# A change to a kernel

A Trainium2 kernel in Tile for eight cores. Each change is traced through the code before it is run; then its result is given, and at the end why.

## The inputs

From the reference program:

~~~python
D_MODEL = 1024
BATCH = 1
SEQ = 512
DEPTH = 2
GRID_W = 64
CTX_LEN = 256
HEAD_DIM = 64
NA_HEADS = 8
NA_WIDTH = NA_HEADS * HEAD_DIM
WIN_R = 8
WIN_C = 16
GQA_Q_HEADS = 8
GQA_KV_HEADS = 2
GQA_GROUP = GQA_Q_HEADS // GQA_KV_HEADS
GQA_WIDTH = GQA_Q_HEADS * HEAD_DIM
GQA_KV_WIDTH = GQA_KV_HEADS * HEAD_DIM
Q_BLOCK = 128
ROPE_THETA = 10000.0
ROT_AXIS = HEAD_DIM // 2
EPS = 1e-6
SPLIT_SIZES = (NA_WIDTH, NA_WIDTH, GQA_KV_WIDTH, GQA_KV_WIDTH,
               NA_WIDTH, GQA_WIDTH, NA_WIDTH, GQA_WIDTH, D_MODEL, D_MODEL)
KV_COLS = 2 * NA_WIDTH + 2 * GQA_KV_WIDTH
IN_COLS = sum(SPLIT_SIZES)
kernel_name = "hybrid_na_gqa_prefix_dit"
_drawn_inputs = setup_float32
def setup_float32(seed: int = 0) -> dict:
    key = jax.random.key(0)
    ks = jax.random.split(key, 16)
    f32 = jnp.float32
    nrm = lambda k, shape, s: jax.random.normal(k, shape, f32) * s
    return {
        "x": nrm(ks[0], (BATCH, SEQ, D_MODEL), 1.0),
        "c": nrm(ks[1], (BATCH, D_MODEL), 1.0),
        "ctx": nrm(ks[2], (BATCH, CTX_LEN, D_MODEL), 1.0),
        "c_ctx": nrm(ks[3], (D_MODEL,), 1.0),
        "w_ada": nrm(ks[4], (DEPTH, D_MODEL, 3 * D_MODEL), D_MODEL ** -0.5),
        "b_ada": nrm(ks[5], (DEPTH, 3 * D_MODEL), 0.02),
        "norm_g": 1.0 + nrm(ks[6], (DEPTH, D_MODEL), 0.05),
        "w_in": nrm(ks[7], (DEPTH, D_MODEL, IN_COLS), D_MODEL ** -0.5),
        "q_norm_a": 1.0 + nrm(ks[8], (DEPTH, HEAD_DIM), 0.05),
        "k_norm_a": 1.0 + nrm(ks[9], (DEPTH, HEAD_DIM), 0.05),
        "q_norm_b": 1.0 + nrm(ks[10], (DEPTH, HEAD_DIM), 0.05),
        "k_norm_b": 1.0 + nrm(ks[11], (DEPTH, HEAD_DIM), 0.05),
        "rpb": nrm(ks[12], (DEPTH, NA_HEADS, 2 * WIN_R - 1, 2 * WIN_C - 1), 0.1),
        "w_o_a": nrm(ks[13], (DEPTH, NA_WIDTH, D_MODEL), NA_WIDTH ** -0.5),
        "w_o_b": nrm(ks[14], (DEPTH, GQA_WIDTH, D_MODEL), GQA_WIDTH ** -0.5),
        "w_out": nrm(ks[15], (DEPTH, D_MODEL, D_MODEL), D_MODEL ** -0.5),
    }
def setup_float32(seed=0):
    import zlib
    import numpy as np
    out = dict(_drawn_inputs(seed))
    spreads = {}
    factors = {'b_ada': 3.645,
     'norm_g': 3.98,
     'q_norm_a': 8.0,
     'k_norm_a': 8.0,
     'q_norm_b': 8.0,
     'k_norm_b': 8.0,
     'rpb': 8.0}
    for name, (base, spread) in spreads.items():
        noise = np.random.default_rng([zlib.crc32(name.encode()), seed]).standard_normal(out[name].shape)
        drawn = base * np.exp(spread * noise) if base else spread * noise
        out[name] = __import__('jax').numpy.asarray(drawn.astype(out[name].dtype))
    for name, factor in factors.items():
        out[name] = (out[name] * factor).astype(out[name].dtype)
    return out
def setup_inputs():
    return {k: jnp.asarray(v).astype(jnp.bfloat16) for k, v in setup_float32(0).items()}
~~~

## The kernel

This version passes the check below. Lines that stand in the diff are not repeated here, as marked.

~~~python
import numpy as np
import ml_dtypes
import concourse.tile as tile
import concourse.bass as bass
from concourse import mybir
AF = mybir.ActivationFunctionType
OP = mybir.AluOpType
AX = mybir.AxisListType
BF, F32, F32R, F16 = mybir.dt.bfloat16, mybir.dt.float32, mybir.dt.float32r, mybir.dt.float16
ALL = ("core_a", "core_b", "hbm")
G = [list(range(8))]
SL = [(0, 3), (1, 5), (3, 7), (5, 8)]
XL = [(0, 4), (0, 6), (2, 8), (4, 8)]
XO = [0, 4, 10, 16]
NEG = -1e30
LO, HI, FULL = slice(0, 64), slice(64, 128), slice(0, 128)
def input_shard_spec():
    return {
        "ctx": (None, ALL, None),
        "w_ada": (None, None, ALL),
        "b_ada": (None, ALL),
        "rpb": (None, ALL, None, None),
    }
def _tables():
    cst = np.zeros((128, 512), np.float32)
    cst[:, 0:128] = np.eye(128)
    cst[:, 128:256] = 1.0 / 1024
    cst[0:64, 256:320] = 1.0 / 64
    cst[64:128, 320:384] = 1.0 / 64
    cst[0:64, 384:448] = np.eye(64)
    for h in range(2):
        for a in range(2):
            for j in range(16):
                cst[64 + a * 32 + h * 16 + j, 384 + 64 + h * 32 + a * 16 + j] = 1.0
    cst = cst.astype(ml_dtypes.bfloat16)
    tok = np.arange(512)
    col = (tok // 64) * 8 + tok % 8
    row = (tok % 64) // 8
    inv = 1.0 / (10000.0 ** (np.arange(16, dtype=np.float32) / 16))
    rope = np.zeros((64, 2, 512), np.float32)
    for a, pos in enumerate((row, col)):
        ang = pos[None, :].astype(np.float32) * inv[:, None].astype(np.float32)
        for h in range(2):
            s = slice(h * 32 + a * 16, h * 32 + a * 16 + 16)
            rope[s, 0] = np.cos(ang)
            rope[s, 1] = np.sin(ang) if h == 0 else -np.sin(ang)
    rope = rope.reshape(64, 2, 8, 2, 32).transpose(0, 1, 3, 2, 4).reshape(64, 2, 2, 256)
    p = np.arange(128)
    kc0 = (p // 64) * 8 + p % 8
    mask = np.full((128, 20, 8), NEG, np.float32)
    for kt in range(4):
        for s in range(*XL[kt]):
            qc = s * 8 + np.arange(8)
            cs = np.clip(qc - 8, 0, 48)
            kc = 16 * kt + kc0
            ok = (kc[:, None] >= cs[None]) & (kc[:, None] < cs[None] + 16)
            mask[:, XO[kt] + s - XL[kt][0], :] = np.where(ok, 0.0, NEG)
    return cst, np.ascontiguousarray(rope), mask.reshape(128, 160).astype(ml_dtypes.bfloat16)
def kernel(tc, ins, outs):
    nc = tc.nc
    v, sc, gp, pe = nc.vector, nc.scalar, nc.gpsimd, nc.tensor
    out = outs[0]
    x, c, ctx, c_ctx = ins["x"], ins["c"], ins["ctx"], ins["c_ctx"]
    w_ada, b_ada, norm_g, w_in = ins["w_ada"], ins["b_ada"], ins["norm_g"], ins["w_in"]
    pid = nc.partition_id()
    cst_np, rope_np, mask_np = _tables()
    cst_d = nc.inline_tensor(cst_np, name="cst_d")
    rope_d = nc.inline_tensor(rope_np, name="rope_d")
    mask_d = nc.inline_tensor(mask_np, name="mask_d")
    zero_d = nc.inline_tensor(np.zeros((2, 512), ml_dtypes.bfloat16), name="zero_d")
    rscr = nc.dram_tensor("rscr", (2, 512), BF, kind="Internal")
    escr = nc.dram_tensor("escr", (2, 16, 15, 32), BF, kind="Internal")
    with tc.sbuf_pool(name="sb", bufs=1) as sb, tc.psum_pool(name="psA", bufs=1) as psA, \
            tc.psum_pool(name="psB", bufs=4) as psB, tc.manual_schedule():
        sc.preload_act_table_set("natural_log_exp_and_others")
        def wide(tag):
            return psA.tile([128, 1024], F32, name=tag)
        def bank():
            return psB.tile([128, 512], F32, name="B")
        def T(shape, dt, name):
            return sb.tile(shape, dt, name=name)
        cv2 = T([128, 2, 8], BF, "cv2")
        wada = T([128, 2, 8, 384], BF, "wada")
        wsrc = w_ada.rearrange("l (p k) c -> l p k c", p=128)
        cst = T([128, 512], BF, "cst")
        rows = T([32, 128], BF, "rows")
        rows2 = T([4, 128], BF, "rows2")
        xn = T([64, 1024], BF, "xn")
        cn = T([32, 1024], BF, "cn")
# ... lines 90 to 107 stand in the diff
        WOUT = T([128, 8, 1024], BF, "WOUT")
        COLS = {"k": [(0, 1, 64), (1024, 4, 64)], "q": [(1280, 1, 64), (1792, 1, 64)],
                "v": [(512, 1, 64), (1152, 4, 64)], "z": [(2304, 1, 64), (2816, 1, 64)],
                "g": [(3328, 1, 128), (4352, 1, 128)]}
        def load_win(l, names):
            for nm in names:
                for i, (base, div, n) in enumerate(COLS[nm]):
                    off = (pid // div if div > 1 else pid) * n + base
                    nc.sync.dma_start(out=WC[nm][:, :, i * n:i * n + n],
                                      in_=w_in[l, :, bass.ds(off, n)].rearrange("(k p) c -> p k c", p=128))
        def conv(nm, e):
            if nm in "kq":
                e.tensor_copy(WF[nm][:, :, 0:64], WC[nm][:, :, 0:64])
                for h in range(2):
                    e.tensor_copy(WF[nm][:, :, 64 + 32 * h:96 + 32 * h].rearrange("p k (a j) -> p k a j", a=2),
                                  WC[nm][:, :, 64:128].rearrange("p k (a h j) -> p k h a j", a=2, h=2)[:, :, h])
            else:
                e.tensor_copy(WF[nm][:], WC[nm][:])
        def load_wo(l):
            for i in range(2):
                hs = slice(4 * i, 4 * i + 4)
                nc.sync.dma_start(out=WO[0:64, hs], in_=ins["w_o_a"][l].rearrange("(h p) c -> p h c", p=64)[:, hs])
                nc.sync.dma_start(out=WO[64:128, hs], in_=ins["w_o_b"][l].rearrange("(h p) c -> p h c", p=64)[:, hs])
            for i in range(4):
                hs = slice(2 * i, 2 * i + 2)
                nc.sync.dma_start(out=WOUT[:, hs], in_=ins["w_out"][l].rearrange("(k p) c -> p k c", p=128)[:, hs])
        load_win(0, "kq")
# ... lines 135 to 149 stand in the diff
        XT = T([128, 8, 96], F32, "XT")
        QA, KA, QB, KB = (T([128, 768], F32R, n) for n in ("QA", "KA", "QB", "KB"))
        VA = T([128, 6, 128], F16, "VA")
        VB = T([128, 6, 128], F16, "VB")
        BIAS = T([128, 20, 8, 8], BF, "BIAS")
        MOD = [T([128, 8, 6], F32, f"MOD{l}") for l in range(2)]
        HF = [T([128, 8 * n, 8], F32R, f"HF{n}") for n in (64, 32)]
        AT = [T([128, 8, 96], F16, f"AT{l}") for l in range(2)]
        TG = [T([128, 8, 2, 96], F16, f"TG{l}") for l in range(2)]
# ... lines 159 to 167 stand in the diff
        sqk = [T([128, 512], F32R, f"sqk{i}") for i in range(2)]
        rq = [T([128, 512], F32, f"rq{i}") for i in range(2)]
        nb = [T([128, 512], F32, f"nb{i}") for i in range(2)]
        pt = [T([128, 512], F16, f"pt{i}") for i in range(6)]
# ... lines 172 to 177 stand in the diff
        att = T([128, 768], F16, "att")
        tg = [T([128, 8, 2, n], F16, f"tg{n}") for n in (64, 32)]
        sg = [T([128, 512], F32, f"sg{i}") for i in range(2)]
        t1 = [t[:] for t in sg]
        m1 = [T([128, 4, 96], F16, f"m1{i}") for i in range(2)]
        m2 = [T([128, 4, 96], F16, f"m2{i}") for i in range(2)]
        mg = T([128, 8, 96], F16, "mg")
        xf = T([128, 8, 64], BF, "xf")
        xo = T([128, 512], BF, "xo")
        cs_ = T([128, 2, 8], F32, "cs_")
        ce = T([128, 2, 8], F32, "ce")
        chl = T([128, 4, 8], F16, "chl")
# ... lines 190 to 201 stand in the diff
        gp.memset(zt[:], 1.0)
        gp.tensor_copy(KA[64:65, :], zt[64:65, :])
        gp.tensor_copy(KB[0:1, :], zt[0:1, :])
        shared = [t[:] for t in MOD + HF + AT + TG + [OUT_]]
        with tc.collective(replica_groups=G, shared_outs=shared, sems=20) as cc:
            sems = iter(cc.sems)
            def bcast(dst, src, **kw):
                s = next(sems)
                inc = cc.remote_dma_broadcast_einops(dst, src, remote_sem=s, **kw)
                cc.wait_inc(s, inc, acquire=[dst])
            mods = {}
            def mod_part(l):
                mp = bank()[:, 0:12].rearrange("p (b q) -> p b q", b=3)
                for b in range(3):
                    for k in range(8):
                        pe.matmul(mp[:, b], lhsT=wada[:, l, k, b * 128:b * 128 + 128], rhs=chl[:, :, k],
                                  start=(k == 0), stop=(k == 7))
                mm = T([128, 3, 4], F32, f"mm{l}")
                my = T([128, 3, 2], F32, f"my{l}")
                v.tensor_copy(mm[:], mp)
                v.tensor_tensor(out=my[:], in0=mm[:, :, 0:2], in1=mm[:, :, 2:4], op=OP.add)
                v.tensor_tensor(out=my[:], in0=my[:], in1=vec[:, 16 + 3 * l:19 + 3 * l].unsqueeze(2).to_broadcast([128, 3, 2]), op=OP.add)
                bcast(MOD[l][:], my[:].rearrange("p a b -> p (a b)"), repeat="R p f -> S p R f")
            def mod_use(l):
                md = MOD[l][:].rearrange("p r (b q) -> p (r b) q", q=2)
                gs = T([128, 8, 2], F32, f"gs{l}")
                v.scalar_tensor_tensor(gs[:], md[:, 8:16], 1.0, vec[:, 8 * l:8 * l + 8].unsqueeze(2).to_broadcast([128, 8, 2]), op0=OP.add, op1=OP.mult)
# ... lines 229 to 236 stand in the diff
            pe.matmul(pr[:, 0:4], lhsT=rows2[:], rhs=ident[0:4, 0:4], start=True, stop=True)
            qb_ = T([128, 4], BF, "qb_")
            xps = wide("OA")[:].rearrange("p (b t) -> p b t", b=8)
            for b in range(8):
                pe.matmul(xps[:, b, 0:64], lhsT=xn[:, b * 128:b * 128 + 128], rhs=ident[0:64, 0:64], start=True, stop=True)
# ... lines 242 to 247 stand in the diff
            v.tensor_scalar(qkv[:, 0:2], pr2[:, 0:2], 0.125, None, op0=OP.mult)
            v.tensor_copy(qkv[:, 2:4], pr2[:, 2:4])
            def norm_h(l):
                ms = bank()
                for k in range(8):
                    pe.matmul(ms[:, 0:96], lhsT=on1024, rhs=sq[:, k], start=(k == 0), stop=(k == 7))
                sc.activation(rs[:], ms[:, 0:96], AF.Ln, bias=eps[:])
                sc.activation(rs[:], rs[:], AF.Exp, scale=-0.5)
                for s, n in ((slice(64, 96), 32), (slice(0, 64), 64)):
                    v.tensor_tensor(out=ht[:, :, s], in0=XT[:, :, s], in1=rs[:, s].unsqueeze(1).to_broadcast([128, 8, n]), op=OP.mult)
                if l == 0:
                    mod_use(0)
                sh, gs, gt = mods[l]
                for q, s in ((1, slice(64, 96)), (0, slice(0, 64))):
                    for b in range(8):
                        d = hf[q][:].rearrange("p t b -> p b t")[:, b]
                        if b in (2, 5, 7):
                            sc.activation(d, ht[:, b, s], AF.Identity, scale=gs[:, b, q:q + 1], bias=sh[:, b, q:q + 1])
                        else:
                            v.tensor_scalar(d, ht[:, b, s], gs[:, b, q:q + 1], sh[:, b, q:q + 1], op0=OP.mult, op1=OP.add)
                bcast(hv[1].rearrange("p R t b -> p R (t b)"), hf[1][:].rearrange("p t b -> p (t b)"), repeat="R p f -> S p R f")
                for i in range(2):
                    ts = slice(32 * i, 32 * i + 32)
                    bcast(hv[0][:, :, ts].rearrange("p R t b -> p R (t b)"), hf[0][:, ts].rearrange("p t b -> p (t b)"), repeat="R p f -> S p R f")
            def bias_tables(l):
                for kt in range(4):
                    s0, s1 = SL[kt]
                    o = XO[kt] + s0 - XL[kt][0]
                    n = s1 - s0
                    hi = 32 - (s0 - (2 * kt - 1)) * 8
# ... lines 278 to 298 stand in the diff
                rc = lambda k: HF[1][:, :, k]
                rx = lambda i: (lambda k: hv[0][:, :, 32 * i:32 * i + 32, k])
                rfull = lambda k: HF[0][:, :, k]
                xi = lambda t, i: t.rearrange("p (R t) -> p R t", R=8)
                def kq_bank(rhs, q):
                    ps = bank()
                    px(ps[:, 0:256], "k", rhs)
                    if q:
                        px(ps[:, 256:512], "q", rhs)
                    return ps
                def chain1(ps, n, i):
                    sc.activation(sqk[i % 2][:, 0:n], ps[:, 0:n], AF.Square)
                    ss = bank()
                    pe.matmul(ss[:, 0:n], lhsT=bd64, rhs=sqk[i % 2][:, 0:n], start=True, stop=True)
                    sc.activation(rq[i % 2][:, 0:n], ss[:, 0:n], AF.Ln, bias=eps[:])
                    sc.activation(rq[i % 2][:, 0:n], rq[i % 2][:, 0:n], AF.Exp, scale=-0.5)
                KQ = ((KA, KB, 2 + l, slice(0, 256)), (QA, QB, l, slice(256, 512)))
                def scale(dst, ps, r, cols, gi, part):
                    v.scalar_tensor_tensor(dst, ps[part, cols], qkv[part, gi:gi + 1], r[part, cols], op0=OP.mult, op1=OP.mult)
                def scale3(dst, ps, r, cols, gi, part):
                    v3 = lambda t: t.rearrange("p (R t) -> p R t", R=8)
# ... lines 320 to 333 stand in the diff
                    n2 = nb[i][:].rearrange("p (a t) -> p a t", a=2)
                    cos = lambda s: rope[s, 0, i].unsqueeze(1).to_broadcast([s.stop - s.start, 2, 256])
                    sin = lambda s: rope[s, 1, i].unsqueeze(1).to_broadcast([s.stop - s.start, 2, 256])
                    o2 = lambda t: t.rearrange("p (a t) -> p a t", a=2)
# ... lines 338 to 391 stand in the diff
                    q = QA[0:64, qt * 128:qt * 128 + 128]
                    pe.matmul(ps[:, 0:n], lhsT=q, rhs=KA[0:64, ks[0] * 64:ks[0] * 64 + n], start=True, stop=False)
                    for i, s in enumerate(ks):
                        kt, half = s // 2, s % 2
                        o = XO[kt] + 2 * qt - XL[kt][0]
                        pe.matmul(ps[:, i * 64:i * 64 + 64], lhsT=BIAS[:, o:o + 2].rearrange("p a b c -> p (a b c)"),
# ... lines 398 to 418 stand in the diff
                        ps = bank()
                        q = QB[64:128, t * 128:t * 128 + 128]
                        pe.matmul(ps[:], lhsT=q, rhs=KB[64:128, 0:512], start=True, stop=True)
# ... lines 422 to 429 stand in the diff
                        s0, s1 = SL[kt]
                        o = XO[kt] + s0 - XL[kt][0]
                        probs(i, QA, KA, kt, s0 * 64, s1 * 64, BIAS[:, o:o + s1 - s0].rearrange("p a b c -> p (a b c)"))
                    else:
                        probs(i, QA, KA, kt, 0, 512, None)
                def pva(i):
                    kt = KTS[i]
                    s0, s1 = SL[kt] if kt < 4 else (0, 8)
                    pe.matmul(oa[:, s0 * 64:s1 * 64], lhsT=VA[:, kt], rhs=pt[i][:, 0:(s1 - s0) * 64], start=(i == 0), stop=(i == 5))
                def pb(i):
# ... lines 440 to 466 stand in the diff
                        pe.matmul(mr[0:1, t * 128:t * 128 + 128], lhsT=mc[:, t:t + 1], rhs=ident, start=True, stop=True)
                    sc.activation(QA[64:65, 512:768], mr[0:1, 0:256], AF.Copy, scale=-1.0)
                    sc.activation(QB[0:1, 512:768], mr[0:1, 256:512], AF.Copy, scale=-1.0)
                    for i in range(2):
                        st = bank()
# ... lines 472 to 477 stand in the diff
                pb(0)
                pb(1)
                for i in range(6):
                    if i + 2 < 6:
                        pb(i + 2)
# ... lines 483 to 512 stand in the diff
                    for h in range(8):
                        for i, r in ((0, LO), (1, HI)):
                            pe.matmul(oo[i][:, b, 0:n], lhsT=WO[r, h, b * 128:b * 128 + 128], rhs=AT[l][r, h, 0:n], start=(h == 0), stop=(h == 7))
                    if b % 4 == 3:
                        i = b // 4
                        bs = slice(4 * i, 4 * i + 4)
                        v.tensor_tensor(out=m1[i][:, :, 0:n], in0=oo[0][:, bs, 0:n], in1=TG[l][:, bs, 0, 0:n], op=OP.mult)
# ... lines 520 to 534 stand in the diff
                        v.scalar_tensor_tensor(XT[:, b, s], ot[:, s], gt[:, b, q:q + 1], XT[:, b, s], op0=OP.mult, op1=OP.add)
                    if l == 0:
                        sc.activation(sq[:, b], XT[:, b], AF.Square)
                    else:
# ... lines 539 to 552 stand in the diff
        for i in range(2):
            ov = out[0, :, 512 * i:512 * i + 512].rearrange("(r s c) d -> r c s d", r=8, s=8)
            for r in range(8):
                (nc.sync if r % 2 else nc.scalar).dma_start(out=ov[r], in_=OUT[i][r * 8:r * 8 + 8])
~~~

## The check

Each version is built for the chip and then run in the instruction-level simulator with its race detector on. The run must end, and the outputs must be finite and agree with the reference within bounds. A version can fail by a data race, a semaphore race, a deadlock, NaN or inf, wrong values, a read of memory that it has not written, or a refusal by the build. The simulator fills memory that was never written with NaN and refuses most reads of bytes that still belong to an earlier tile. Tile gives a tile its slot at its first write; tiles of one tag take their slots in the order in which the code first writes them, while other ready work may be reordered; a deadlock over slots is found when the kernel is built.

## Change 1, to the kernel above

~~~diff
--- before.py
+++ after.py
@@ -90,18 +90,19 @@
         nc.sync.dma_start(out=cv2[:, 0, :], in_=c[0, :].rearrange("(p k) -> p k", p=128))
         nc.scalar.dma_start(out=cv2[:, 1, :], in_=c_ctx[:].rearrange("(p k) -> p k", p=128))
         nc.sync.dma_start(out=wada[:, 0, 0:4], in_=wsrc[0, :, 0:4])
-        nc.scalar.dma_start(out=cst[:], in_=cst_d[:, :])
         nc.sync.dma_start(out=wada[:, 0, 4:8], in_=wsrc[0, :, 4:8])
         v.memset(rows[:], 0.0)
         nc.scalar.dma_start(out=rows[16:22, :], in_=b_ada[:, :].flatten().rearrange("(r p) -> r p", p=128))
         nc.scalar.dma_start(out=rows[0:16, :], in_=norm_g[:, :].flatten().rearrange("(r p) -> r p", p=128))
-        nc.scalar.dma_start(out=cn[:], in_=ctx[0])
+        nc.scalar.dma_start(out=cst[:], in_=cst_d[:, :])
         nc.sync.dma_start(out=xn[:], in_=x[0].rearrange("(r c) d -> r c d", c=64)[:, bass.ds(pid * 8, 8), :])
-        for r0, nm in ((0, "q_norm_"), (2, "k_norm_")):
-            for i in range(2):
-                nc.scalar.dma_start(out=rows2[r0:r0 + 2, 64 * i:64 * i + 64], in_=ins[nm + "ab"[i]][:, :])
-        nc.scalar.dma_start(out=rscr[:, :], in_=zero_d[:, :])
-        nc.scalar.dma_start(out=rscr[:, 8:473], in_=ins["rpb"][:, 0].rearrange("l a b -> l (a b)"))
+        def late_loads():
+            nc.scalar.dma_start(out=cn[:], in_=ctx[0])
+            nc.scalar.dma_start(out=rscr[:, :], in_=zero_d[:, :])
+            nc.scalar.dma_start(out=rscr[:, 8:473], in_=ins["rpb"][:, 0].rearrange("l a b -> l (a b)"))
+            for r0, nm in ((0, "q_norm_"), (2, "k_norm_")):
+                for i in range(2):
+                    nc.scalar.dma_start(out=rows2[r0:r0 + 2, 64 * i:64 * i + 64], in_=ins[nm + "ab"[i]][:, :])
         WC = {n: T([128, 8, w], BF, "WC" + n) for n, w in (("k", 128), ("q", 128), ("v", 128), ("z", 128), ("g", 256))}
         WF = {n: T([128, 8, w], F32R, "WF" + n) for n, w in (("k", 128), ("q", 128), ("v", 128), ("z", 128), ("g", 256))}
         WO = T([128, 8, 1024], BF, "WO")
@@ -135,15 +136,11 @@
         rope = T([128, 2, 2, 256], F32, "rope")
         mask = T([128, 20, 8], BF, "mask")
         TB = [T([128, 8, 32], BF, f"TB{l}") for l in range(2)]
-        nc.sync.dma_start(out=rope[64:128], in_=rope_d[:, :, :, :])
-        nc.sync.dma_start(out=mask[:], in_=mask_d[:, :].rearrange("p (s c) -> p s c", c=8))
-        for l in range(2):
-            nc.scalar.dma_start(out=escr[l], in_=bass.AP(rscr, l * 512, [[1, 16], [31, 15], [1, 32]]))
         def load_tb(l):
             for g2 in range(2):
                 nc.sync.dma_start(out=TB[l][g2 * 64:g2 * 64 + 64].rearrange("p a b -> p (a b)"),
                                   in_=bass.AP(escr, (l * 16 + g2 * 8) * 480, [[32, 8], [480, 8], [1, 256]]))
-        cf = T([128, 256], F32R, "cf")
+        cf = T([128, 128], F32R, "cf")
         eps = T([128, 1], F32, "eps")
         vec = T([128, 32], F32, "vec")
         qkv = T([128, 4], F32, "qkv")
@@ -159,9 +156,9 @@
         OUT_ = T([128, 8, 512], BF, "OUT")
         OUT = [OUT_[64 * i:64 * i + 64] for i in range(2)]
         hv = [HF[q][:].rearrange("p (R t) b -> p R t b", R=8) for q in range(2)]
-        ident, on1024, bd64 = cst[:, 0:128], cf[:, 0:128], cf[:, 128:256]
+        ident, on1024, bd64 = cst[:, 0:128], cst[:, 128:256], cf[:]
         zt = T([128, 768], F32, "zt")
-        sq = T([128, 8, 96], F32R, "sq")
+        sq = T([128, 8, 96], BF, "sq")
         rs = T([128, 96], F32, "rs")
         ht = T([128, 8, 96], F32, "ht")
         hf = [T([128, n, 8], F32R, f"hf{n}") for n in (64, 32)]
@@ -172,6 +169,7 @@
         mm_ = T([128, 4], F32, "mm_")
         ma, mb, mc = (T([128, 4], BF, n) for n in ("ma", "mb", "mc"))
         mbc = T([128, 4], BF, "mbc")
+        vt = T([128, 768], F16, "vt")
         sz = T([128, 768], F32, "sz")
         lnd = T([128, 768], F32, "lnd")
         t2 = [lnd[:, 0:512], zt[:, 0:512]]
@@ -190,12 +188,13 @@
         v.memset(eps[:], 1e-6)
         v.tensor_scalar(cs_[:], cv2[:], -1.0, 80.0, op0=OP.mult, op1=OP.min)
         sc.activation(ce[:], cs_[:], AF.Exp)
+        late_loads()
         v.tensor_scalar(ce[:], ce[:], 1.0, None, op0=OP.add)
         v.reciprocal(ce[:], ce[:])
         v.tensor_tensor(out=cs_[:], in0=cv2[:], in1=ce[:], op=OP.mult)
         v.tensor_copy(chl[:, 0:2], cs_[:])
         v.tensor_tensor(out=chl[:, 2:4], in0=cs_[:], in1=chl[:, 0:2], op=OP.subtract)
-        v.tensor_copy(cf[:], cst[:, 128:384])
+        v.tensor_copy(cf[:], cst[:, 256:384])
         gp.memset(zt[:], 0.0)
         for t, s in ((QA, HI), (QB, LO), (KA, HI), (KB, LO)):
             gp.tensor_copy(t[s, :], zt[s, :])
@@ -229,8 +228,11 @@
                 mods[l] = (md[:, 0:8], gs, md[:, 16:24])
             vps = bank()
             pe.matmul(vps[:, 0:32], lhsT=rows[:], rhs=ident[0:32, 0:32], start=True, stop=True)
-            sc.activation(vec[:], vps[:, 0:32], AF.Copy)
+            v.tensor_copy(vec[:], vps[:, 0:32])
             mod_part(0)
+            nc.sync.dma_start(out=rope[64:128], in_=rope_d[:, :, :, :])
+            nc.sync.dma_start(out=mask[:], in_=mask_d[:, :].rearrange("p (s c) -> p s c", c=8))
+            load_win(0, "vz")
             conv("k", gp)
             conv("q", gp)
             pr = bank()
@@ -242,6 +244,8 @@
                 pe.matmul(xps[:, b, 64:96], lhsT=cn[:, b * 128:b * 128 + 128], rhs=ident[0:32, 0:32], start=True, stop=True)
             v.tensor_copy(XT[:], xps[:, :, 0:96])
             sc.activation(sq[:], XT[:], AF.Square)
+            for l in range(2):
+                nc.scalar.dma_start(out=escr[l], in_=bass.AP(rscr, l * 512, [[1, 16], [31, 15], [1, 32]]))
             v.tensor_copy(qb_[:], pr[:, 0:4])
             pr2 = bank()
             pe.matmul(pr2[:, 0:4], lhsT=cst[:, 384:512], rhs=qb_[:], start=True, stop=True)
@@ -278,21 +282,23 @@
                     src = TB[l][:, ::-1, hi - 8 * n:hi][:, :, ::-1].rearrange("p r (s c) -> p s r c", c=8)
                     gp.tensor_tensor(out=BIAS[:, o:o + n], in0=src,
                                      in1=mask[:, o:o + n].unsqueeze(2).to_broadcast([128, n, 8, 8]), op=OP.add)
-            gp.memset(BIAS[:], NEG)
-            gp.memset(VA[:], 1.0)
-            gp.memset(VB[:], 1.0)
-            load_tb(0)
+            conv("v", gp)
             for l in range(2):
                 cq = l == 0
                 xc = lambda t: t[:, 0:512].rearrange("p (R t) -> p R t", R=8)
                 if l == 0:
                     norm_h(0)
-                    sc.activation(WC["v"][0:1, 0, 0:1], HF[1][0:1, 0, 0:1].bitcast(F32), AF.Copy)
-                    load_win(0, "vzg")
+                    gp.memset(BIAS[:], NEG)
+                    conv("z", gp)
+                    load_tb(0)
+                    sc.activation(WC["g"][0:1, 0, 0:1], HF[1][0:1, 0, 0:1].bitcast(F32), AF.Copy)
+                    load_win(0, "g")
                     nc.sync.dma_start(out=wada[:, 1], in_=wsrc[1])
                     load_wo(0)
                     load_tb(1)
-                bias_tables(l)
+                    bias_tables(0)
+                    gp.memset(VA[:], 1.0)
+                    gp.memset(VB[:], 1.0)
                 def px(dst, nm, rhs, off=0):
                     for k in range(8):
                         pe.matmul(dst, lhsT=WF[nm][:, k, off:off + 128], rhs=rhs(k), start=(k == 0), stop=(k == 7))
@@ -320,14 +326,6 @@
                     v.scalar_tensor_tensor(dst, v3(ps[part, cols]), qkv[part, gi:gi + 1], v3(r[part, cols]), op0=OP.mult, op1=OP.mult)
                 def chunk(t, i, part):
                     return t[part, 0:512].rearrange("p (R h t) -> p R h t", R=8, h=2)[:, :, i, :]
-                pc = kq_bank(rc, cq)
-                px0 = kq_bank(rx(0), True)
-                chain1(pc, 512 if cq else 256, 0)
-                for TA, TB_, gi, cols in KQ[:2 if cq else 1]:
-                    scale(TA[LO, 512:768], pc, rq[0], cols, gi, LO)
-                    scale(TB_[HI, 512:768], pc, rq[0], cols, gi, HI)
-                px1 = kq_bank(rx(1), True)
-                chain1(px0, 512, 1)
                 def rope_b(i, ps, r):
                     for j, (TA, TB_, gi, cols) in enumerate(KQ):
                         scale(nb[i][HI, cols], ps, r, cols, gi, HI)
@@ -338,54 +336,52 @@
                     a, b = slice(64, 96), slice(96, 128)
                     gp.tensor_tensor(out=o2(t2[i])[a], in0=n2[b], in1=sin(b), op=OP.mult)
                     v.tensor_tensor(out=o2(t2[i])[b], in0=n2[a], in1=sin(a), op=OP.mult)
-                    v.tensor_tensor(out=o2(t1[i])[HI], in0=n2[HI], in1=cos(HI), op=OP.mult)
+                    (v if i else gp).tensor_tensor(out=o2(t1[i])[HI], in0=n2[HI], in1=cos(HI), op=OP.mult)
                 def rope_add(i):
                     for TA, TB_, gi, cols in KQ:
                         v3 = lambda t: t[HI, cols].rearrange("p (R t) -> p R t", R=8)
-                        v.tensor_tensor(out=chunk(TB_, i, HI), in0=v3(t1[i]), in1=v3(t2[i]), op=OP.add)
+                        (v if i else gp).tensor_tensor(out=chunk(TB_, i, HI), in0=v3(t1[i]), in1=v3(t2[i]), op=OP.add)
+                def pieces(nm, out_, rhs, off, ks):
+                    for k in ks:
+                        pe.matmul(out_, lhsT=WF[nm][:, k, off:off + 128], rhs=rhs(k), start=(k == 0), stop=(k == 7))
+                def sig_a(ps, e):
+                    v.tensor_scalar(e, ps, -1.0, 35.0, op0=OP.mult, op1=OP.min)
+                def sig_b(e):
+                    sc.activation(e, e, AF.Exp)
+                    sc.activation(e, e, AF.Ln, bias=1.0)
+                def sig_c(dst, e):
+                    sc.activation(dst, e, AF.Exp, scale=-1.0)
+                pc = kq_bank(rc, cq)
+                vt_ = wide("OA")[:, 0:768]
+                px(vt_[:, 512:768], "v", rc)
+                chain1(pc, 512 if cq else 256, 0)
+                for TA, TB_, gi, cols in KQ[:2 if cq else 1]:
+                    scale(TA[LO, 512:768], pc, rq[0], cols, gi, LO)
+                    scale(TB_[HI, 512:768], pc, rq[0], cols, gi, HI)
+                px0 = kq_bank(rx(0), True)
+                chain1(px0, 512, 1)
+                px1 = kq_bank(rx(1), True)
                 rope_b(0, px0, rq[1])
                 for TA, TB_, gi, cols in KQ:
                     scale3(chunk(TA, 0, LO), px0, rq[1], cols, gi, LO)
                 rope_add(0)
-                if l == 0:
-                    conv("v", gp)
+                pieces("v", vt_[:, 0:512], rfull, 0, range(0, 4))
                 chain1(px1, 512, 0)
+                pieces("v", vt_[:, 0:512], rfull, 0, range(4, 8))
                 for TA, TB_, gi, cols in KQ:
                     scale3(chunk(TA, 1, LO), px1, rq[0], cols, gi, LO)
                 rope_b(1, px1, rq[0])
-                rope_add(1)
-                vp = wide("OA")[:, 0:768].rearrange("p (t c) -> p t c", t=6)
-                for t in (4, 5, 0, 1, 2, 3):
-                    for k in range(8):
-                        lt = HF[0][:, t * 128:t * 128 + 128, k] if t < 4 else HF[1][:, (t - 4) * 128:(t - 3) * 128, k]
-                        pe.matmul(vp[:, t], lhsT=lt, rhs=WF["v"][:, k, :], start=(k == 0), stop=(k == 7))
-                sc.activation(VA[:, :, 0:64], vp[:, :, 0:64], AF.Copy)
-                sc.activation(VB[:, :, 64:128], vp[:, :, 64:128], AF.Copy)
-                def sigmoid_of(ps, n, dst, i, view=None):
-                    e = sg[i % 2]
-                    v.tensor_scalar(e[:, 0:n], ps[:, 0:n], -1.0, 35.0, op0=OP.mult, op1=OP.min)
-                    sc.activation(e[:, 0:n], e[:, 0:n], AF.Exp)
-                    sc.activation(e[:, 0:n], e[:, 0:n], AF.Ln, bias=1.0)
-                    src = e[:, 0:n]
-                    sc.activation(dst, src.rearrange("p (s f) -> p s f", s=8) if view else src, AF.Exp, scale=-1.0)
-                if l == 0:
-                    conv("z", gp)
+                sc.activation(vt[:], vt_, AF.Copy)
                 zx = bank()
                 px(zx[:], "z", rfull)
-                sigmoid_of(zx, 512, sz[:, 0:512], 0)
-                v.tensor_tensor(out=sz[:, 0:512], in0=sz[:, 0:512], in1=zx[:], op=OP.mult)
-                if cq:
-                    zc = bank()
-                    px(zc[:, 0:256], "z", rc)
-                    sigmoid_of(zc, 256, sz[:, 512:768], 1)
-                    v.tensor_tensor(out=sz[:, 512:768], in0=sz[:, 512:768], in1=zc[:, 0:256], op=OP.mult)
-                def mrow(TQ, srow, cols, cm):
+                rope_add(1)
+                def mrow(TQ, srow, cols, cm, mr=None):
                     mr = bank()
                     n = len(cm)
                     for t, m in enumerate(cm):
                         pe.matmul(mr[0:1, t * 128:t * 128 + 128], lhsT=m, rhs=ident, start=True, stop=True)
                     sc.activation(TQ[srow:srow + 1, cols], mr[0:1, 0:n * 128], AF.Copy, scale=-1.0)
-                for qt in range(4):
+                def max_a(qt):
                     ps = bank()
                     ks = range(max(0, 2 * qt - 1), min(8, 2 * qt + 3))
                     n = len(ks) * 64
@@ -398,21 +394,31 @@
                                   rhs=ident[:, half * 64:half * 64 + 64], start=False, stop=(i == len(ks) - 1))
                     pe.matmul(ps[:, n:n + 256], lhsT=q, rhs=KA[0:64, 512:768], start=True, stop=True)
                     v.reduce_max(ma[:, qt:qt + 1], ps[:, 0:n + 256], axis=AX.X)
+                sig_a(zx[:], sg[0][:])
+                max_a(0)
+                max_a(1)
+                sig_b(sg[0][:])
+                sig_c(sz[:, 0:512], sg[0][:])
+                vp = wide("OB")[:, 0:768].rearrange("p (t c) -> p t c", t=6)
+                for t in range(6):
+                    pe.matmul(vp[:, t], lhsT=vt[:, t * 128:t * 128 + 128], rhs=ident, start=True, stop=True)
+                max_a(2)
+                v.tensor_tensor(out=sz[:, 0:512], in0=sz[:, 0:512], in1=zx[:], op=OP.mult)
+                max_a(3)
+                sc.activation(VA[:, :, 0:64], vp[:, :, 0:64], AF.Copy)
+                sc.activation(VB[:, :, 64:128], vp[:, :, 64:128], AF.Copy)
                 if cq:
+                    zc = bank()
+                    px(zc[:, 0:256], "z", rc)
                     for i, (TQ, TK, part) in enumerate(((QA, KA, LO), (QB, KB, HI))):
                         ps = bank()
                         for t in range(2):
                             pe.matmul(ps[:, 256 * t:256 * t + 256], lhsT=TQ[part, 512 + t * 128:640 + t * 128], rhs=TK[part, 512:768], start=True, stop=True)
                         v.reduce_max(mc[:, 2 * i:2 * i + 2], ps[:].rearrange("p (t k) -> p t k", t=2), axis=AX.X)
-                mrow(QA, 64, slice(0, 512), [ma[:, t:t + 1] for t in range(4)])
-                def probs(i, TQ, TK, kt, q0, q1, bias):
-                    st = bank()
-                    n = q1 - q0
-                    if bias is not None:
-                        pe.matmul(st[:, 0:n], lhsT=ident, rhs=bias, start=True, stop=False)
-                    pe.matmul(st[:, 0:n], lhsT=TK[:, kt * 128:kt * 128 + 128], rhs=TQ[:, q0:q1], start=(bias is None), stop=True)
-                    sc.activation(pt[i][:, 0:n], st[:, 0:n], AF.Exp)
-                KTS = (4, 5, 0, 1, 2, 3)
+                    sig_a(zc[:, 0:256], sg[1][:, 0:256])
+                    sig_b(sg[1][:, 0:256])
+                    sig_c(sz[:, 512:768], sg[1][:, 0:256])
+                    v.tensor_tensor(out=sz[:, 512:768], in0=sz[:, 512:768], in1=zc[:, 0:256], op=OP.mult)
                 def max_b(j):
                     pc_ = bank()
                     for t in (2 * j, 2 * j + 1):
@@ -422,8 +428,14 @@
                         pe.matmul(pc_[:, 256 * (t % 2):256 * (t % 2) + 256], lhsT=q, rhs=KB[64:128, 512:768], start=True, stop=True)
                         v.reduce_max(mb[:, t:t + 1], ps[:], axis=AX.X)
                     v.reduce_max(mbc[:, 2 * j:2 * j + 2], pc_[:].rearrange("p (t k) -> p t k", t=2), axis=AX.X)
-                oa = wide("OA")[:, 0:768]
-                ob = wide("OB")[:, 0:768]
+                def probs(i, TQ, TK, kt, q0, q1, bias):
+                    st = bank()
+                    n = q1 - q0
+                    if bias is not None:
+                        pe.matmul(st[:, 0:n], lhsT=ident, rhs=bias, start=True, stop=False)
+                    pe.matmul(st[:, 0:n], lhsT=TK[:, kt * 128:kt * 128 + 128], rhs=TQ[:, q0:q1], start=(bias is None), stop=True)
+                    sc.activation(pt[i][:, 0:n], st[:, 0:n], AF.Exp)
+                KTS = (4, 5, 0, 1, 2, 3)
                 def pa(i):
                     kt = KTS[i]
                     if kt < 4:
@@ -440,27 +452,51 @@
                     probs(i, QB, KB, KTS[i], 0, 512, None)
                 def pvb(i):
                     pe.matmul(ob[:, 0:512], lhsT=VB[:, KTS[i]], rhs=pt[i][:], start=(i == 0), stop=(i == 5))
-                def post(o_, num, den, cols):
+                def post_a(o_, num, den, cols):
                     sc.activation(lnd[num, cols], o_[den, cols], AF.Ln)
                     sc.activation(lnd[num, cols], lnd[num, cols], AF.Exp, scale=-1.0)
+                def post_b(o_, num, den, cols):
                     v.tensor_tensor(out=lnd[num, cols], in0=lnd[num, cols], in1=sz[num, cols], op=OP.mult)
                     v.tensor_tensor(out=att[num, cols], in0=lnd[num, cols], in1=o_[num, cols], op=OP.mult)
+                def post(*a):
+                    post_a(*a)
+                    post_b(*a)
+                if l == 0:
+                    conv("g", gp)
                 max_b(0)
+                ga = wide("OB")
+                px(ga[:, 0:512], "g", rfull, 0)
+                mrow(QA, 64, slice(0, 512), [ma[:, t:t + 1] for t in range(4)])
+                oa = wide("OA")[:, 0:768]
+                sig_a(ga[:, 0:512], sg[0][:])
+                max_b(1)
                 pa(0)
                 pa(1)
-                max_b(1)
+                sig_b(sg[0][:])
+                sig_c(tg[0][:, :, 0, :], sg[0][:].rearrange("p (s f) -> p s f", s=8))
+                v.tensor_tensor(out=mb[:], in0=mb[:], in1=mbc[:], op=OP.max)
+                if cq:
+                    for j in range(2):
+                        px(ga[:, 512 + 256 * j:768 + 256 * j], "g", rc, 128 * j)
+                    sig_a(ga[:, 512:1024], sg[1][:])
                 pva(0)
                 pa(2)
                 pva(1)
                 pa(3)
                 pva(2)
-                v.tensor_tensor(out=mb[:], in0=mb[:], in1=mbc[:], op=OP.max)
+                mrow(QB, 0, slice(0, 512), [mb[:, t:t + 1] for t in range(4)])
                 pa(4)
                 pva(3)
                 pa(5)
                 pva(4)
-                mrow(QB, 0, slice(0, 512), [mb[:, t:t + 1] for t in range(4)])
+                if cq:
+                    sig_b(sg[1][:])
+                    sig_c(tg[1][:].rearrange("p s j f -> p j s f"), sg[1][:].rearrange("p (j s f) -> p j s f", j=2, s=8))
+                gb = bank()
+                px(gb[:], "g", rfull, 128)
+                sig_a(gb[:], sg[0][:])
                 pva(5)
+                ob = wide("OB")[:, 0:768]
                 if cq:
                     mr = bank()
                     for t in range(4):
@@ -472,6 +508,11 @@
                         for j, (TQ, TK) in enumerate(((QA, KA), (QB, KB))):
                             pe.matmul(st[:, 256 * j:256 * j + 256], lhsT=TK[:, 512 + i * 128:640 + i * 128], rhs=TQ[:, 512:768], start=True, stop=True)
                         sc.activation(pt[i][:], st[:], AF.Exp)
+                sig_b(sg[0][:])
+                sig_c(tg[0][:, :, 1, :], sg[0][:].rearrange("p (s f) -> p s f", s=8))
+                bcast(TG[l][:, :, :, 0:64], tg[0][:], rearrange="R p S j f -> S p R j f")
+                if cq:
+                    bcast(TG[l][:, :, :, 64:96], tg[1][:], rearrange="R p S j f -> S p R j f")
                     for j, (V_, o_) in enumerate(((VA, oa), (VB, ob))):
                         for i in range(2):
                             pe.matmul(o_[:, 512:768], lhsT=V_[:, 4 + i], rhs=pt[i][:, 256 * j:256 * j + 256], start=(i == 0), stop=(i == 1))
@@ -483,30 +524,14 @@
                     pvb(i)
                     if i == 1:
                         post(oa, LO, HI, slice(0, 768 if cq else 512))
-                if cq:
-                    post(ob, HI, LO, slice(512, 768))
-                    bcast(AT[l][:, :, 64:96], att[:, 512:768].rearrange("p (s f) -> p s f", s=8), rearrange="R p S f -> S p R f")
+                        if l == 0:
+                            mod_part(1)
+                            mod_use(1)
+                    if i == 3 and cq:
+                        post(ob, HI, LO, slice(512, 768))
+                        bcast(AT[l][:, :, 64:96], att[:, 512:768].rearrange("p (s f) -> p s f", s=8), rearrange="R p S f -> S p R f")
                 post(ob, HI, LO, slice(0, 512))
                 bcast(AT[l][:, :, 0:64], att[:, 0:512].rearrange("p (s f) -> p s f", s=8), rearrange="R p S f -> S p R f")
-                if l == 0:
-                    conv("g", gp)
-                n_ = 0
-                for j in range(2):
-                    g_ = bank()
-                    px(g_[:], "g", rfull, 128 * j)
-                    sigmoid_of(g_, 512, tg[0][:, :, j, :], j, True)
-                if cq:
-                    g_ = bank()
-                    for j in range(2):
-                        px(g_[:, 256 * j:256 * j + 256], "g", rc, 128 * j)
-                    e = sg[0]
-                    v.tensor_scalar(e[:], g_[:], -1.0, 35.0, op0=OP.mult, op1=OP.min)
-                    sc.activation(e[:], e[:], AF.Exp)
-                    sc.activation(e[:], e[:], AF.Ln, bias=1.0)
-                    sc.activation(tg[1][:].rearrange("p s j f -> p j s f"), e[:].rearrange("p (j s f) -> p j s f", j=2, s=8), AF.Exp, scale=-1.0)
-                bcast(TG[l][:, :, :, 0:64], tg[0][:], rearrange="R p S j f -> S p R j f")
-                if cq:
-                    bcast(TG[l][:, :, :, 64:96], tg[1][:], rearrange="R p S j f -> S p R j f")
                 n = 96 if cq else 64
                 oo = [wide(t)[:].rearrange("p (b t) -> p b t", b=8) for t in ("OA", "OB")]
                 for b in range(8):
@@ -520,15 +545,15 @@
                         v.tensor_tensor(out=m2[i][:, :, 0:n], in0=oo[1][:, bs, 0:n], in1=TG[l][:, bs, 1, 0:n], op=OP.mult)
                         v.tensor_tensor(out=mg[:, bs, 0:n], in0=m1[i][:, :, 0:n], in1=m2[i][:, :, 0:n], op=OP.add)
                 if l == 0:
-                    sc.activation(WC["k"][0:1, 0, 0:1], AT[0][0:1, 0, 0:1], AF.Copy)
+                    gp.tensor_copy(WC["k"][0:1, 0, 0:1], AT[0][0:1, 0, 0:1])
                     load_win(1, "kqvzg")
-                    mod_part(1)
+                    bias_tables(1)
+                    for nm in "kqv":
+                        conv(nm, gp)
                 gt = mods[l][2]
-                if l == 0:
-                    mod_use(1)
-                ots = [bank()[:].rearrange("p (b t) -> p b t", b=4) for _ in range(2)]
+                ots = [bank()[:].rearrange("p (b t) -> p b t", b=4) for _ in range(4)]
                 for b in range(8):
-                    ot = ots[b // 4][:, b % 4, 0:n]
+                    ot = ots[b % 4][:, b // 4, 0:n]
                     for k in range(8):
                         pe.matmul(ot, lhsT=WOUT[:, k, b * 128:b * 128 + 128], rhs=mg[:, k, 0:n], start=(k == 0), stop=(k == 7))
                     for q, s in ((0, slice(0, 64)), (1, slice(64, 96)))[:2 if cq else 1]:
@@ -539,14 +564,14 @@
                         sc.activation(xf[:, b], XT[:, b, 0:64], AF.Copy)
                         if b % 4 == 3:
                             i = b // 4
-                            fp = bank()
+                            fp = wide("OA" if i == 0 else "OB")
                             for j in range(4):
                                 pe.matmul(fp[64 * i:64 * i + 64, j * 128:j * 128 + 128], lhsT=xf[:, 4 * i + j], rhs=ident, start=True, stop=True)
-                            v.tensor_copy(xo[64 * i:64 * i + 64], fp[64 * i:64 * i + 64, :])
+                            v.tensor_copy(xo[64 * i:64 * i + 64], fp[64 * i:64 * i + 64, 0:512])
                             bcast(OUT[i], xo[64 * i:64 * i + 64], repeat="R p f -> S p R f")
                 if l == 0:
                     norm_h(1)
-                    for nm in "kqvzg":
+                    for nm in "zg":
                         conv(nm, gp)
                     sc.activation(WO[0:1, 0, 0:1], HF[0][0:1, 511, 0:1].bitcast(F32), AF.Copy)
                     load_wo(1)
~~~

### Trace

1. Hunks in order.
- Setup loads: `cst` moves down the scalar queue. `cn`, `rscr` and `rows2` move into `late_loads()`. The `rope`, `mask` and `escr` loads move later.
- `cf` shrinks to 128 columns, `sq` becomes BF, `on1024` reads `cst`, and `vt` is new.
- `vec` is copied by the vector engine, and `load_win(0, "vz")` moves up.
- `conv("v")`, `conv("z")`, the `BIAS`/`VA`/`VB` fills and the gate on `WC["g"]` are rearranged.
- V is computed transposed in tag OA, copied to `vt`, then turned through `ident` into tag OB.
- z and g sigmoids become `sig_a/b/c`. The g matmuls go to `ga` (OB) and `gb` (B), and the TG broadcasts precede the AT ones.
- `mod_part(1)`/`mod_use(1)` move into the `pvb` loop. `bias_tables(1)` and layer 1's k, q, v conversions precede the output projection.
- `ots` takes four B banks, and `fp` takes OA/OB.

2. Late loads: is anything read before its load? `late_loads()` is called after the `ce` Exp. The first reader of `rows2` is `pr`, and `cn` is read by the `xps` matmuls; both come later. `rscr` is zeroed, then filled at 8:473, then read by the `escr` DMA issued after the `sq` activation. `load_tb(0)` reads `escr` after `norm_h(0)`. `mask` and `rope` are issued after `mod_part(0)`, ahead of `bias_tables(0)` and `rope_b`. Writers precede readers throughout, so Tile has each edge to record.

3. Constants. `cf` takes `cst[:, 256:384]`, the block-diagonal 1/64, and `bd64 = cf[:]` matches `sqk` in F32R. `on1024` is `cst[:, 128:256]`, BF, with `sq` now BF, so the operand pair agrees. 1/1024 is exact in bf16, and squares rounded to 8 bits average over 1024 terms. Bytes per partition: minus 512 (`cf`), minus 1536 (`sq`), plus 1536 (`vt`), so space falls.

4. Weights. `conv("v")` and `conv("z")` read what `load_win(0, "vz")` loads. `WC["g"]` is gated on HF[1], loaded, then converted at `conv("g", gp)` before `px(ga...)`. For layer 1, `conv` of k, q, v follows `load_win(1, ...)`, and layer 0's last use of those WF tiles (`pieces`, `kq_bank`) is earlier in program order. z and g convert after `norm_h(1)`, past `px(gb[:], "g", ...)`. No stale weight is read.

5. V path. `px(vt_[:, 512:768], "v", rc)` lies in the second bank of OA; `pieces` k=0..3 and k=4..7 write columns 0:512 in the first. Does splitting the group around `chain1` lose bits? A start clears only its own bank in the Trainium skill's PSUM page, and `chain1` starts in a B bank, so the k=4 matmul still adds. Then `vt` [128, 768] F16 feeds `vp[:, t]` as `vt[:, t*128:...]` transposed by `ident`: t=0..3 image tokens, t=4,5 context, the old order. F16 with BF operands already meet in `lhsT=WO[...]`, `rhs=AT[...]`. The ones in `VA`/`VB` come from memsets before the two Copy activations, which leave the other halves alone, so they last into layer 1.

6. Wide tags. OA order: `xps`, `vt_`, `oa`, `oo[0]`, and at the end `fp` for i=0. `vt_` ends at the `vt` copy before `pva(0)`. OB order: `vp`, `ga`, `ob`, `oo[1]`, `fp` for i=1. `vp` is read by the VA/VB copies before `px(ga[:, 0:512])`; `ga` ends at `sig_a(ga[:, 512:1024], ...)`, ahead of the first write of `ob` in the `cq` block. `fp` follows the m1/m2 reads. Every release precedes the next first write.

7. The four B slots. Call the sequence in layer 0: pc 0, ss 1, px0 2, ss 3, px1 4, ss 5, zx 6, `max_a(0)` 7, `max_a(1)` 8, `max_a(2)` 9, `max_a(3)` 10. Number 4 needs pc, whose `scale` calls precede it. Number 5 needs 1, which is done. Number 6 needs px0, finished by `scale3`. Could zx, held for the later multiply, block `max_a(3)`? Number 10 needs 6, and `sz[:, 0:512] ... in1=zx[:]` stands just before `max_a(3)`: it clears by one line. zc is 11, the two score banks 12 and 13; the zc multiply precedes `max_b(0)`, whose three tiles hold three slots at most. `gb` is read at once by `sig_a`.

8. Projection banks. `ots` holds four: b=0..3 at row 0, b=4..7 at row 1. The b=4 start clears the bits of bank 0 after group b=0 has ended, and the data stays. No other B tile is first written in that loop, because `fp` left the pool. `ms` of `norm_h(1)` comes after the last read of every `ots`. A stuck slot, the obvious danger with all four taken, does not arise.

9. Moved engine work. `rope_b(0)` and `rope_add(0)` on gp touch `nb`, `rope`, `sg`, `lnd`, `QB`, `KB`, all SBUF, so the bar on GpSimd reaching PSUM is respected. Pool instructions need waits when another core's partitions are read; operands here are tracked tiles, so Tile emits them. `sg[0]` is reused by `sig_a(zx[:], ...)` after `rope_add(0)` in program order. `gp.tensor_copy(WC["k"]..., AT[0]...)` is SBUF only.

10. Shapes of the gates. `tg[0][:, :, 0, :]` is [128, 8, 64] against 512 split by s=8. `tg[1]` as p j s f is [128, 2, 8, 32] against `sg[1]`, and `ga` columns 512+256j follow j. Both agree.

11. Cross-core reuse of HF: can a peer's layer 1 broadcast overwrite HF while this core still reads it? A peer sends after `norm_h(1)`, which needs `XT`, hence `mg`, hence all of TG from every core. This core's TG send follows `gb`, its last HF matmul in layer 0; matmuls complete in program order, so rc and rfull reads are finished too. The ACT gate read of HF[1] precedes the sigmoid activations. The chain survives although AT now goes last. TG, AT and MOD have a copy per layer.

12. Broadcast count: MOD 2, HF 6, TG 3, AT 3, OUT 2, sum 16 of 20 semaphores, each used once, and all cores follow one order. `mod_use(1)` waits for MOD[1] after this core has issued its own send, and no send of MOD[1] depends on a peer's later work, so there is no cycle. How `wait_inc` is placed on a queue is not printed.

13. Attention order. `mrow(QA...)` follows all four `max_a`; `mrow(QB...)` follows the max of `mb` and `mbc` and precedes `pb(0)`. In the context part, `pt[0]` and `pt[1]` are rewritten after `pva(1)`, and `pb(0)` follows their use. `post(ob, ..., 512:768)` at i=3 reads the second bank of `ob`, complete by then. BIAS for layer 1 is written after layer 0's last `pa`.

14. Weighing: no fault was found. The riskiest new access is the peers' write of HF in layer 1, closed by `bcast(TG[l][:, :, :, 0:64], tg[0][:], ...)`, which follows `px(gb[:], "g", rfull, 128)`. What remains is builder behaviour not visible here. The version is expected to pass.

Verdict before the run: it passes the check (chance of passing: 87 in 100).

### Result

The version passed the check.

## Why change 1 passed

A near version deadlocked:

~~~text
concourse.bass_interp.DeadlockException: Deadlock detected!
Tile B_1514 (needed by I-1515, InstMatmult from kernel.py::569) is waiting for a slot of tag 'B' (without tag= or offset=, a tile's tag is its name) of pool 'psB' (bufs=4); all of that tag's slots are held by B_1470, B_1471, B_1472, B_1473.
If the tiles on a line above must be live at the same time, raise bufs= for their tag or give some of them another tag.
Core 0, ins I-1516, InstMatmult from kernel.py::569 deadlocked waiting for instruction I-1515, InstMatmult from kernel.py::569 to start in instruction I-1516
[cut]
~~~

From that version to this one:

~~~diff
--- before.py
+++ after.py
@@ -565,8 +565,8 @@
                         if b % 4 == 3:
                             i = b // 4
-                            fp = bank()
+                            fp = wide("OA" if i == 0 else "OB")
                             for j in range(4):
                                 pe.matmul(fp[64 * i:64 * i + 64, j * 128:j * 128 + 128], lhsT=xf[:, 4 * i + j], rhs=ident, start=True, stop=True)
-                            v.tensor_copy(xo[64 * i:64 * i + 64], fp[64 * i:64 * i + 64, :])
+                            v.tensor_copy(xo[64 * i:64 * i + 64], fp[64 * i:64 * i + 64, 0:512])
                             bcast(OUT[i], xo[64 * i:64 * i + 64], repeat="R p f -> S p R f")
                 if l == 0:
~~~

The tightest place is the output projection of layer 1. `ots = [bank()[:]... for _ in range(4)]` takes every slot of tag B, since psB has bufs=4. `ots[b % 4][:, b // 4, 0:n]` makes b=0..3 write all four, and b=4..7 write them again, so none can be released at b=3.

At b=3 the code already builds the first output half through `fp`. The near version wrote `fp = bank()`, a fifth B tile. Its message says B_1514 waits for a slot of tag B while B_1470 to B_1473 hold all four; these are the four `ots` tiles: their numbers are consecutive, and the 40 numbers from 1474 to 1513 match the 32 matmuls, four adds and four Copy activations of b=0..3 in layer 1. The matmuls for b=4..7 stand behind the waiting `fp` matmul in TensorE's program order, so the slots could never come free. Raising nothing else, that is a certain cycle; Tile found it while building, so no program reached a chip.

The passing line `fp = wide("OA" if i == 0 else "OB")` takes `fp` out of B. The earlier tiles of OA and OB are `oo[0]` and `oo[1]`, whose last reads are the m1 and m2 multiplies before the projection. `fp` then has 1024 columns, hence the copy of `0:512`.

The rule, that a tile waits for its tag's slots, comes from the message.

The trace in hindsight. Step 8 decided it: it counts four `ots` banks and says no other B tile is first written in that loop "because `fp` left the pool". Step 6 supplies the other half, that `fp` in OA and OB follows the m1/m2 reads. Step 7 is false where it ties each tile to the one four numbers before it, as in "Number 10 needs 6": the message shows a tile waiting only when all slots of its tag are held, so number 10 can take the slot of 7, 8 or 9, each released after its `reduce_max`, and `zx` alone could not block it. Its conclusion that no slot is stuck there still holds.

Step 14 ranked the peers' write of HF as the riskiest access; the near run shows the B slots were at least as tight. Step 2 rests on Tile tracking DRAM tensors such as `rscr` and `escr`. Step 12 left open how `wait_inc` is placed: by default it holds no engine, and later uses of the acquired buffer wait. The pass settles that this build found no slot cycle; it settles nothing about the chip.

To carry over. When a change makes a group of tiles fill every slot of a PSUM tag, check each other tile of that tag first written before the group's last use, and check that a tile moved to another tag follows that tag's last reads.
